# A change to a kernel

A Trainium2 kernel in raw Bass. Each change is traced through the code before it is run; then its result is given, and at the end why.

## The inputs

From the reference program:

~~~python
D_MODEL = 1024
BATCH = 1
SEQ = 1024
DEPTH = 1
N_MEM = 256
EPS = 1e-6
NEG_INF = -1e30
Q_BLOCK = 128
MLA_HEADS = 8
MLA_NOPE = 64
MLA_ROPE = 32
MLA_V = 64
MLA_Q_RANK = 256
MLA_KV_RANK = 128
ROPE_THETA = 10000.0
NSA_HEADS = 8
NSA_KV_GROUPS = 2
NSA_HD = 64
CMP_LEN = 32
CMP_STRIDE = 16
CMP_HIDDEN = 128
SLC_LEN = 64
SLC_TOPK = 16
WIN = 512
FORCE_SCORE = 1e9
REL_BUCKETS = 32
REL_MAX_EXACT = 16
REL_MAX_DIST = 512
MEM_HEADS = 4
MEM_HD = 64
N_EXPERTS = 32
TOP_K = 4
D_FF = 1024
SWIGLU_LIMIT = 7.0
SWIGLU_ALPHA = 1.702
MOE_BLOCK = 128
D_MIX = MLA_HEADS * MLA_V + NSA_HEADS * NSA_HD
IN_SPLIT_SIZES = (MLA_Q_RANK, MLA_KV_RANK, MLA_ROPE, NSA_HEADS * NSA_HD) + (NSA_KV_GROUPS * NSA_HD,) * 6 + (3 * NSA_HEADS,)
IN_COLS = sum(IN_SPLIT_SIZES)
kernel_name = "hymba_mla_nsa_t5bias_memxattn_gptoss_moe"
~~~

## The kernel

This version passes the check below. Parts that the changes do not touch are left out, as marked.

~~~python
from contextlib import ExitStack
import numpy as np
import concourse.bass as bass
from concourse import mybir
F32 = mybir.dt.float32
U32 = mybir.dt.uint32
I32 = mybir.dt.int32
ALU = mybir.AluOpType
ACT = mybir.ActivationFunctionType
AX = mybir.AxisListType
P = 128
D = 1024
S = 1024
NT = S // P
KD = D // P
EPS = 1e-6
NEG = -1e30
HM, NOPE, ROPE, VD = 8, 64, 32, 64
QK = NOPE + ROPE
QR, KVR = 256, 128
HN, G, HD = 8, 2, 64
HPG = HN // G
CMP_LEN, CMP_STRIDE, CMP_HID = 32, 16, 128
NCMP = (S - CMP_LEN) // CMP_STRIDE + 1
WIN = 512
BUCKETS, MAX_EXACT, MAX_DIST = 32, 16, 512
N_MEM, MH, MHD = 256, 4, 64
NE, TOPK, FF = 32, 4, 1024
# ... lines 29 to 32 left out
C_KC, C_VC, C_KS, C_VS, C_KW, C_VW, C_GT = 928, 1056, 1184, 1312, 1440, 1568, 1696
REV = S + P
PASS = 256
NPASS = NE + (S * TOPK - NE) // PASS
NOBODY = 1 << 20
CAP = S
CREDIT = 8
# ... lines 40 to 43 left out
    def __init__(self, eng, sem, turn=0, per=0):
        self.eng, self.sem, self.base, self.per, self.n = eng, sem, turn * per, per, 0
# ... lines 46 to 51 left out
def bcast(ap, shape):
    return ap.to_broadcast(shape)
# ... lines 54 to 57 left out
def add_tools(nc, e, ctx):
    e.sb = lambda n, s, d=F32: ctx.enter_context(nc.sbuf_tensor(n, s, d))
    e.sems, e.plain_sems = [], []
    def sem(name):
        e.sems.append(nc.alloc_semaphore(name=name))
        return e.sems[-1]
    def dma_sem(name):
        e.plain_sems.append(nc.alloc_semaphore(name=name))
        return e.plain_sems[-1]
# ... lines 67 to 69 left out
    e.dma_sem = dma_sem
    ctx.callback(clear_all)
# ... lines 72 to 108 stand in the diff
        onehot = sb("onehot", [BUCKETS, REV])
# ... lines 110 to 120 stand in the diff
                give_credit(pool, e.sems)
            @block.sync
            def _(sp):
                sp.dma_start(onehot[:, :], e.c_onehot).then_inc(s_in, 16)
                sp.dma_start(negrow[:, :], e.c_negrow).then_inc(s_in, 16)
                sp.dma_start(negwin[:, :], e.c_negwin).then_inc(s_in, 16)
                sp.dma_start(ident[:, :], e.c_ident).then_inc(s_in, 16)
                sp.dma_start(bgu[:, :], e.b_gate_up[0]).then_inc(s_in, 16)
                sp.wait_ge(s_tab, CREDIT + 1)
# ... lines 130 to 139 stand in the diff
                dve.wait_ge(s_in, CREDIT + 16 * 6)
                for k, neg in enumerate((negrow, negwin)):
                    dve.wait_ge(s_rows, CREDIT + k + 1)
                    dve.tensor_tensor(rev[:, k, :].rearrange("h (c n) -> h c n", c=3), ps[0:HN + 1, 0:3, 0:REV // 3],
                                      neg[:, :].rearrange("h (c n) -> h c n", c=3), ALU.add).then_inc(s_rowsum, 1)
                dve.wait_ge(s_rows, CREDIT + 3)
                dve.tensor_copy(e.bgT[:, :, :].rearrange("p (b j) n -> p b j n", b=4),
                                ps[:, 4:8, 0:4 * NE].rearrange("p b (j n) -> p b j n", n=NE)).then_inc(s_rowsum, 1)
            @block.tensor
            def _(pe):
                pe.wait_ge(s_in, CREDIT + 16 * 6)
                for k in range(2):
                    if k:
                        pe.wait_ge(s_rowsum, CREDIT + 1)
                    for c in range(3):
                        mm = pe.matmul(ps[0:HN + 1, c, 0:REV // 3], table[:, :], onehot[:, c * (REV // 3):(c + 1) * (REV // 3)],
                                       start=True, stop=True)
                    mm.then_inc(s_rows, 1)
                for half in range(2):
                    for j in range(8):
                        n = half * 8 + j
                        mm = pe.transpose(ps[:, 4 + n // 4, (n % 4) * NE:(n % 4 + 1) * NE],
                                          bgu[:, 2 * P * j + half:2 * P * (j + 1):2], ident[0:NE, 0:NE])
                mm.then_inc(s_rows, 1)
def stage_project(nc, e):
    with ExitStack() as ctx:
        sb, sem, ps = add_tools(nc, e, ctx)
        def pair(name, shape):
            return [sb(name + str(b), shape) for b in range(2)]
# ... lines 169 to 176 stand in the diff
        hT = pair("hT_a", [P, KD, P])
        pr = pair("pr", [P, IN_COLS])
        st1 = pair("st1", [P, 14])
        cn = pair("cn", [P, 384])
        cT = pair("cT", [P, 3, P])
        qk = pair("qk", [P, 2 * HM, QK])
# ... lines 183 to 188 left out
        qkT = pair("qkT", [QK, 2 * HM, P])
        nT = pair("nT", [P, 8, P])
        s_ssq, s_std, s_xn, s_xT, s_hT = (sem("a_" + n) for n in ("ssq", "std", "xn", "xT", "hT"))
        s_pr, s_prA, s_prD, s_st1, s_std1, s_cn, s_cT, s_cTd = (sem("a_" + n) for n in ("proj", "projA", "projD", "st1", "std1", "cn", "cT", "cTd"))
# ... lines 193 to 205 stand in the diff
                        pool.dma_start(x[b][:, :], e.x[0, bass.ds((2 * u + b) * P, P), :]).then_inc(s_x, 16)
                    pool.wait_ge(s_qk, CREDIT + 2 * u)
                    hold(pool, e.pool_passed)
                    for b in range(2):
# ... lines 210 to 215 stand in the diff
                        t = 2 * u + b
# ... lines 217 to 238 left out
            def _(act):
# ... lines 240 to 280 left out
            def _(dve):
                dve.memset(eps[:, :], EPS).then_inc(s_eps, 1)
                dve.wait_ge(e.project_in, 16 * N_PROJECT)
                with dve.Fori(0, NT // 2) as u:
# ... lines 285 to 331 left out
                    for b in range(2):
                        t = 2 * u + b
                        dve.wait_ge(s_up, CREDIT + t + 1)
                        kv = ps[:, 4 * b + 2:4 * b + 4, :].rearrange("p c (n d) -> p c n d", d=NOPE + VD)
                        ch(dve.tensor_copy(qk[b][:, HM:, 0:NOPE].rearrange("p (c n) d -> p c n d", c=2), kv[:, :, :, 0:NOPE]))
                        dve.tensor_copy(v_m[b][:, :, :].rearrange("p (c n) d -> p c n d", c=2), kv[:, :, :, NOPE:]).then_inc(s_upD, 1)
# ... lines 338 to 340 left out
                        dve.tensor_reduce(st2[b][:, :], sqk, AX.X, ALU.add).then_inc(s_st2, 1)
                    for b in range(2):
                        t = 2 * u + b
                        dve.wait_ge(s_std2, CREDIT + t + 1)
# ... lines 345 to 351 stand in the diff
                        x1, x2 = qk[b][:, :, NOPE:NOPE + 16], qk[b][:, :, NOPE + 16:]
                        cos, sin = (bcast(trig[b][:, a:a + 16].unsqueeze(1), [P, 16, 16]) for a in (0, 16))
# ... lines 354 to 357 left out
                        dve.tensor_tensor(x2, ra[b][:, 2, :, :], ra[b][:, 3, :, :], ALU.add).then_inc(s_qk, 1)
# ... lines 359 to 365 left out
            def _(pe):
                pe.wait_ge(e.project_in, 16 * N_PROJECT)
                with pe.Fori(0, NT // 2) as u:
# ... lines 369 to 400 left out
                    for b in range(2):
# ... lines 402 to 404 left out
                        for j in range(8):
                            src = nq[b][:, j * P:(j + 1) * P] if j < 6 else pr[b][:, C_KC + (j - 6) * P:C_KC + (j - 5) * P]
# ... lines 407 to 415 left out
def stage_compress(nc, e):
    with ExitStack() as ctx:
        sb, sem, ps = add_tools(nc, e, ctx)
        ident = sb("ident_c", [P, P])
# ... lines 420 to 425 left out
        gk = sb("gk", [P, HD])
        eps = sb("eps_c", [P, 1])
# ... lines 428 to 430 left out
        sq = sb("sq_c", [NCMP, G, HD])
        st = sb("st_c", [NCMP, G])
        kT = sb("kT_c", [HD, G, NCMP])
        s_in, s_ps, s_dv, s_act, s_out = (sem("c_" + n) for n in ("in", "pe", "dve", "act", "stored"))
        with nc.Block() as block:
            @block.gpsimd
            def _(pool):
                give_credit(pool, e.sems)
            @block.sync
            def _(sp):
                sp.dma_start(ident[:, :], e.c_ident).then_inc(s_in, 16)
                sp.dma_start(gk[:, :], e.g_k_nsa[0].partition_broadcast(P)).then_inc(s_in, 16)
                for i in range(2):
                    for g in range(G):
                        sp.dma_start(kcT[:, i, g, :], e.d_cn[i, g * HD:(g + 1) * HD, :]).then_inc(s_in, 16)
                for i, (a, b, c) in enumerate(((e.cmp_k_w1, e.cmp_k_w2, e.cmp_k_pos), (e.cmp_v_w1, e.cmp_v_w2, e.cmp_v_pos))):
                    sp.dma_start(w1[:, i, :, :], a[0].rearrange("l d f -> d l f")).then_inc(s_in, 16)
                    sp.dma_start(w2[:, i, :], b[0]).then_inc(s_in, 16)
                    sp.dma_start(pos[:, i, :], c[0]).then_inc(s_in, 16)
                sp.wait_ge(s_dv, CREDIT + 11)
                sp.dma_start(e.d_ck.rearrange("g d n -> d g n"), kT[:, :, :]).then_inc(s_out, 16)
                sp.dma_start(e.d_cv.rearrange("g n d -> n g d"), cc[:, G:, :]).then_inc(s_out, 16)
                sp.wait_ge(s_out, CREDIT + 32)
# ... lines 454 to 477 left out
            def _(act):
                for i in range(2):
                    act.wait_ge(s_dv, CREDIT + 4 + 2 * i)
                    act.activation(hid[:, i, :], u[:, i, :], ACT.Gelu_apprx_tanh).then_inc(s_act, 1)
                act.wait_ge(s_dv, CREDIT + 9)
                act.activation(st[:, :], st[:, :], ACT.Sqrt, bias=eps[0:NCMP, 0:1], scale=1.0 / HD).then_inc(s_act, 1)
# ... lines 484 to 486 left out
                def step(ins):
                    ins.then_inc(s_dv, 1)
                    n[0] += 1
                    dve.wait_ge(s_dv, CREDIT + n[0])
# ... lines 491 to 510 left out
def stage_attend(nc, e):
# ... lines 512 to 526 left out
    with ExitStack() as ctx:
        sb, sem, ps = add_tools(nc, e, ctx)
        plain = e.dma_sem
        ident = sb("ident_t", [P, P])
# ... lines 531 to 533 left out
        kn = sb("kn", [P, 2, 2, S])
# ... lines 535 to 544 left out
        s_c, s_gate, s_set = plain("t_const"), plain("t_gates"), plain("t_set")
# ... lines 546 to 568 left out
        with nc.Block() as block:
            @block.gpsimd
            def _(pool):
                pool.memset(sc[:, :, :, :], 0.0).then_inc(s_set, 1)
            @block.sync
            def _(sp):
# ... lines 575 to 601 left out
                sp.dma_start(ident[:, :], e.c_ident).then_inc(s_c, 16)
                sp.wait_ge(e.rev_copied, 16)
                sp.dma_start(mstrip[:, :], e.bias_rows(0, HN, 0, S)).then_inc(s_c, 16)
                sp.dma_start(cvalid[:, :], e.c_cvalid).then_inc(s_c, 16)
                load_mla(0)
# ... lines 607 to 612 stand in the diff
                        load_nsa(hp + 2)
# ... lines 614 to 619 left out
            def _(pe):
# ... lines 621 to 727 left out
            def _(dve):
                n = [0]
                def step(ins):
                    ins.then_inc(s_dch, 1)
                    n[0] += 1
                    dve.wait_ge(s_dch, n[0])
# ... lines 734 to 749 left out
                def copies(u, g):
                    for h in range(2):
                        if not by_scalar(h, g) and g < TURNS[u + 1] - TURNS[u]:
                            dst, src = copy_probs(dve, u, h, g)
# ... lines 754 to 792 left out
def stage_memory(nc, e):
    with ExitStack() as ctx:
        sb, sem, ps = add_tools(nc, e, ctx)
# ... lines 796 to 880 stand in the diff
        g_q, rb, iota, ebase = sb("g_q", [P, MHD]), sb("rb", [P, NE]), sb("iota", [P, NE]), sb("ebase", [P, NE])
        eps = sb("eps_x", [P, 1])
        tok = sb("tok", [P, NT, TOPK, 2], U32)
        x, y, h3 = e.x3, sb("y_x", [P, 2, D]), sb("h3_x", [P, 2, D])
# ... lines 885 to 889 left out
        pr, pT = sb("pr_x", [P, MH, N_MEM]), sb("pT_x", [P, 2 * MH, P])
        mx, rs = sb("mx_x", [P, NT, MH]), sb("rs_x", [P, NT, MH])
        o, oT = sb("o_x", [P, MH, MHD]), sb("oT_x", [P, 2, P])
        lg, m8, i8, i8f = sb("lg", [P, NT, NE]), sb("m8", [P, NT, 8]), sb("i8", [P, NT, 8], U32), sb("i8f", [P, NT, 8])
# ... lines 894 to 907 stand in the diff
        with nc.Block() as block:
            @block.sync
            def _(sp):
                def load(k):
                    if k >= 2:
                        sp.wait_ge(m["yT"], C + k - 1)
                    sp.dma_start(y[:, k % 2, :], e.d_y[k * P:(k + 1) * P, :]).then_inc(s_y[k % 2], 16)
                    sp.dma_start(x[:, k % NX, :], e.x[0, k * P:(k + 1) * P, :]).then_inc(s_x[k % NX], 16)
                load(0)
# ... lines 917 to 930 stand in the diff
                                 (ebase[:, :], e.c_ebase.partition_broadcast(P)),
                                 (tok[:, :, :, :], e.c_tok.rearrange("(t p) k o -> p t k o", p=P))):
# ... lines 933 to 939 stand in the diff
                        sp.dma_start(e.d_h3[c * P:(c + 1) * P, :], h3[:, c % 2, :]).then_inc(s_h3st[c % 2], 16)
                for i in range(2):
                    sp.wait_ge(s_h3st[i], C + 16 * (NT // 2))
            @block.gpsimd
            def _(pool):
                give_credit(pool, e.sems)
                pool.memset(e.cnt[:, :], 0.0).then_inc(s_set, 1)
                pool.memset(eps[:, :], EPS).then_inc(s_set, 1)
                pool.wait_ge(s_rest, C + 16 * N_REST)
                for d in range(NT):
                    pool.wait_ge(m["slot"], C + d + 1)
                    for k in range(TOPK):
                        pool.indirect_dma_start(out=e.d_tok, out_offset=bass.IndirectOffsetOnAxis(ap=slot[:, d, k:k + 1], axis=0),
                                                in_=tok[:, d, k, :], in_offset=None).then_inc(s_sc, 16)
                pool.wait_ge(s_sc, 64 * NT)
            @block.scalar
            def _(act):
                n = [0]
                def step(ins):
                    ins.then_inc(s_ak, 1)
                    n[0] += 1
                    act.wait_ge(s_ak, C + n[0])
# ... lines 962 to 968 left out
                for t in range(NT + DEEP - 1):
# ... lines 970 to 982 left out
                    if b is not None:
                        act.wait_ge(m["mx"], C + b + 1)
                        for j in range(MH):
                            act.activation(pr[:, j, :], ps[:, 4 + j % 2, (j // 2) * N_MEM:(j // 2 + 1) * N_MEM], ACT.Exp, bias=mx[:, b, j:j + 1],
                                           accum_out=rs[:, b, j:j + 1]).then_inc(m["p"], 1)
# ... lines 988 to 992 left out
            def _(dve):
                n = [0]
                def step(ins):
                    ins.then_inc(s_dv, 1)
                    n[0] += 1
                    dve.wait_ge(s_dv, C + n[0])
# ... lines 999 to 1002 left out
                def turned(dst, src, gain):
# ... lines 1004 to 1008 left out
                def normed_y(k):
                    wait("ssy", k)
                    step(dve.reciprocal(sy[:, k, :], sy[:, k, :]))
                    dve.tensor_tensor(halves(y[:, k % 2, :]), halves(y[:, k % 2, :]), bcast(sy[:, k, :].unsqueeze(2), [P, 2, 512]), ALU.mult).then_inc(m["yn"], 1)
# ... lines 1013 to 1019 stand in the diff
                    if a is not None:
                        wait("yT", a)
                        turned(yT[:, :, :], ps[:, 0:2, :], g_o[:, :]).then_inc(m["yTd"], 1)
                    if b is not None:
# ... lines 1024 to 1026 left out
                        dve.tensor_reduce(sq4[:, b, :], qsq[:, :, :], AX.X, ALU.add).then_inc(m["qsum"], 1)
# ... lines 1028 to 1039 left out
                        dve.tensor_scalar(gs[:, d, 0:1], m8[:, d, 0:1], -1.0, None, ALU.mult).then_inc(m["gx"], 1)
# ... lines 1041 to 1088 left out
                    if d is not None:
                        wait("bd", d)
                        dve.tensor_tensor(halves(x[:, d % NX, :]), ps[:, 2:4, :], halves(x[:, d % NX, :]), ALU.add).then_inc(m["x3"], 1)
                    if c is not None:
                        wait("mo", c)
                        dve.tensor_tensor(halves(x[:, c % NX, :]), ps[:, 0:2, :], halves(x[:, c % NX, :]), ALU.add).then_inc(m["x2"], 1)
                    if a is not None:
                        wait("h2T", a)
                        turned(h2T[:, :, :], ps[:, 2:4, :], g_m[:, :]).then_inc(m["h2Td"], 1)
# ... lines 1098 to 1103 stand in the diff
                        dve.scalar_tensor_tensor(h3[:, c % 2, :], x[:, c % NX, :], s2[:, c:c + 1], g_e[:, :], ALU.mult, ALU.mult).then_inc(m["h3"], 1)
            @block.tensor
            def _(pe):
                def wait(name, k, per=1):
                    if k is not None and k >= 0:
                        pe.wait_ge(m[name], C + per * (min(k, NT - 1) + 1))
# ... lines 1110 to 1117 left out
                pe.wait_ge(s_first, C + 16 * N_FIRST)
                for t in range(NT + DEEP - 1):
# ... lines 1120 to 1123 left out
                        turn(y[:, a % 2, :], 0).then_inc(m["yT"], 1)
                    if b is not None:
# ... lines 1126 to 1132 stand in the diff
                        wait("p", t - 2, MH)
                        turn(h3[:, d % 2, :], 4).then_inc(m["h3T"], 1)
                    if a is not None:
                        wait("yTd", a)
# ... lines 1137 to 1147 stand in the diff
                        wait("yTd", t)
                        wait("x2", t - 3)
                        for j in range(2 * MH):
                            mm = pe.transpose(ps[:, j // 4, (j % 4) * P:(j % 4 + 1) * P], pr[:, j // 2, (j % 2) * P:(j % 2 + 1) * P], ident[:, :])
# ... lines 1152 to 1189 left out
                            mm = pe.matmul(ps[:, 2 + c2, :], gmT[:, :], bdown[:, c2 * 512:(c2 + 1) * 512], start=True, stop=True)
                        mm.then_inc(m["bd"], 1)
# ... lines 1192 to 1197 stand in the diff
                        wait("h2", a)
                        wait("x3", t - 3)
                        turn(h2[:, :], 2).then_inc(m["h2T"], 1)
def stage_plan(nc, e):
    with ExitStack() as ctx:
        sb, sem, ps = add_tools(nc, e, ctx)
# ... lines 1204 to 1206 left out
        plan = sb("plan_f", [P, 4], I32)
        s_in, s_dv, s_out = sem("p_in"), sem("p_dve"), sem("p_out")
        with nc.Block() as block:
            @block.gpsimd
            def _(pool):
                give_credit(pool, e.sems)
            @block.sync
            def _(sp):
                sp.dma_start(iota[:, :], e.c_iota.partition_broadcast(P)).then_inc(s_in, 16)
                sp.dma_start(pidx[:, :], e.c_pidx).then_inc(s_in, 16)
                sp.wait_ge(s_dv, CREDIT + 25)
                sp.dma_start(e.d_plan.rearrange("(p n) -> p n", n=4), plan[:, :]).then_inc(s_out, 16)
                sp.wait_ge(s_out, CREDIT + 16)
                sp.dma_start(e.plan[:, :], e.d_plan.rearrange("(o n) -> o n", o=1)).then_inc(s_out, 16)
                sp.wait_ge(s_out, CREDIT + 32)
            @block.vector
            def _(dve):
                n = [0]
                def step(ins):
                    ins.then_inc(s_dv, 1)
                    n[0] += 1
                    dve.wait_ge(s_dv, CREDIT + n[0])
# ... lines 1229 to 1252 left out
def stage_experts(nc, e):
    with ExitStack() as ctx:
        sb, sem, ps = add_tools(nc, e, ctx)
        NCH = 4
# ... lines 1257 to 1263 stand in the diff
        gg, ss, uu = (sb(n, [P, 2, PASS]) for n in ("gg", "ss", "uu"))
        aT = sb("aT", [P, JD, PASS])
        ys = sb("ys_e", [P, 2, D])
        s_id, s_src, s_dst, s_xT, s_xTc, s_xset = (sem("e_" + n) for n in
            ("ident", "source_rows", "target_rows", "rowsT", "rowsT_copied", "rows_set"))
        s_x, s_st = e.dma_sem("e_rows"), e.dma_sem("e_stored")
        s_wg = [sem(f"e_wg{c}") for c in range(NCH)]
        s_wd = [sem(f"e_wd{c}") for c in range(NCH)]
# ... lines 1272 to 1274 left out
        s_yr, s_sum, s_free, s_out = [e.dma_sem(f"f_in{b}") for b in range(NCH)], e.dma_sem("f_sum"), e.dma_sem("f_read"), e.dma_sem("f_stored")
# ... lines 1276 to 1299 left out
        with nc.Block() as block:
            @block.sync
            def _(sp):
# ... lines 1303 to 1325 left out
            def _(pool):
# ... lines 1327 to 1442 left out
            def _(pe):
# ... lines 1444 to 1492 left out
def program(nc, e):
    with ExitStack() as ctx:
        keep = lambda n, s, d=F32: ctx.enter_context(nc.sbuf_tensor(n, s, d))
        e.bgT = keep("bgT", [P, 16, NE])
# ... lines 1497 to 1503 stand in the diff
        e.d_qm, e.d_km, e.d_vm = d("d_qm", [HM, QK, S]), d("d_km", [HM, QK, S]), d("d_vm", [HM, S, VD])
        e.d_qn_flat = d("d_qn", [HN, HD, S])
# ... lines 1506 to 1510 left out
        e.d_y, e.d_h3 = d("d_y", [S, D]), d("d_h3", [S, D])
        e.d_tok, e.d_ys, e.d_plan = d("d_tok", [NE * CAP, 2], U32), d("d_ys", [S * TOPK, D]), d("d_plan", [4 * P], I32)
# ... lines 1513 to 1519 stand in the diff
                memory_tiles(nc, e, lambda n, s, d=F32: memory.enter_context(nc.sbuf_tensor(n, s, d)))
                stage_setup(nc, e)
# ... lines 1522 to 1528 stand in the diff
        stage_experts(nc, e)
def shape_constants():
    dist = (S - 1) - np.arange(REV)
# ... lines 1532 to 1567 left out
    e.x, e.mem, e.g_attn_norm, e.w_in, e.g_cq, e.w_uq = (dram[n] for n in 'x mem g_attn_norm w_in g_cq w_uq'.split())
    e.g_ckv, e.w_ukv, e.g_q_mla, e.g_k_mla, e.cmp_k_pos, e.cmp_k_w1 = (dram[n] for n in 'g_ckv w_ukv g_q_mla g_k_mla cmp_k_pos cmp_k_w1'.split())
    e.cmp_k_w2, e.cmp_v_pos, e.cmp_v_w1, e.cmp_v_w2, e.g_q_nsa, e.g_k_nsa = (dram[n] for n in 'cmp_k_w2 cmp_v_pos cmp_v_w1 cmp_v_w2 g_q_nsa g_k_nsa'.split())
    e.rel_table, e.g_out_mla, e.g_out_nsa, e.w_out, e.g_mem_norm, e.g_mem_src = (dram[n] for n in 'rel_table g_out_mla g_out_nsa w_out g_mem_norm g_mem_src'.split())
    e.w_mq, e.w_mkv, e.g_mq, e.g_mk, e.w_mo, e.g_moe_norm = (dram[n] for n in 'w_mq w_mkv g_mq g_mk w_mo g_moe_norm'.split())
    e.router_w, e.router_b, e.w_gate_up, e.b_gate_up, e.w_down, e.b_down = (dram[n] for n in 'router_w router_b w_gate_up b_gate_up w_down b_down'.split())
    e.c_onehot, e.c_negrow, e.c_negwin, e.c_ident, e.c_before = (dram[n] for n in 'c_onehot c_negrow c_negwin c_ident c_before'.split())
    e.c_ones, e.c_trig, e.c_inv_d, e.c_post, e.c_post2, e.c_cvalid = (dram[n] for n in 'c_ones c_trig c_inv_d c_post c_post2 c_cvalid'.split())
# ... lines 1576 to 1580 left out
~~~

## The check

Each version is built for the chip and then run in the instruction-level simulator with its race detector on. The run must end, and the outputs must be finite and agree with the reference within bounds. A version can fail by a data race, a semaphore race, a deadlock, NaN or inf, wrong values, a read of memory that it has not written, or a refusal by the build. The simulator fills memory that was never written with NaN and refuses most reads of bytes that still belong to an earlier tile.

## Change 1, to the kernel above

~~~diff
--- before.py
+++ after.py
@@ -72,37 +72,42 @@
     e.sem = sem
     e.ps = ctx.enter_context(nc.psum_tensor("ps" + str(nc.next_id()), [P, 8, 512], F32))
     return e.sb, e.sem, e.ps
-N_MEMORY, N_PROJECT = 5, 28
+N_MEMORY, N_PROJECT = 5, 14
 def front_tiles(nc, e, keep):
     e.w_in_t, e.w_uq_t, e.w_ukv_t = keep("w_in", [P, KD, IN_COLS]), keep("w_uq", [P, 2, HM * QK]), keep("w_ukv", [P, HM * (NOPE + VD)])
     e.ident_a, e.g_x, e.g_c = keep("ident_a", [P, P]), keep("g_x", [P, KD]), keep("g_c", [P, 3])
-    e.g_qk, e.g_qn, e.g_kn = keep("g_qk", [P, 2 * HM, QK]), keep("g_qn", [P, HD]), keep("g_kn", [P, HD])
+    e.g_qk, e.g_qn, e.g_kn = keep("g_qk", [P, 2, QK]), keep("g_qn", [P, HD]), keep("g_kn", [P, HD])
     e.inv_d, e.post, e.post2 = keep("inv_d", [P, 14]), keep("post", [P, 14]), keep("post2", [P, 16])
+    e.x_t, e.trig_t = [keep("x_a" + str(b), [P, D]) for b in range(2)], [keep("trig" + str(b), [P, ROPE]) for b in range(2)]
+    e.rev = keep("rev", [HN + 1, 2, REV])
 def memory_tiles(nc, e, keep):
     e.ident_m, e.w_mkv_t, e.mem_t = keep("ident_m", [P, P]), keep("w_mkv", [P, KD, 2 * MH * MHD]), keep("m", [P, N_MEM // P, D])
     e.gx_m, e.gk_m = keep("gx_m", [P, KD]), keep("gk_m", [P, MHD])
 def load_memory(nc, e, sp):
-    for dst, src in ((e.ident_m[:, :], e.c_ident), (e.mem_t[:, :, :], e.mem[0].rearrange("(t p) d -> p t d", p=P)),
+    for dst, src in ((e.mem_t[:, :, :], e.mem[0].rearrange("(t p) d -> p t d", p=P)), (e.ident_m[:, :], e.c_ident),
                      (e.w_mkv_t[:, :, :], e.w_mkv[0].rearrange("(k p) n -> p k n", p=P)), (e.gk_m[:, :], e.g_mk[0].partition_broadcast(P))):
         sp.dma_start(dst, src).then_inc(e.memory_in, 16)
     with nc.allow_non_contiguous_dma("gain columns, once"):
         sp.dma_start(e.gx_m[:, :], e.g_mem_src[0].rearrange("(k p) -> p k", p=P)).then_inc(e.memory_in, 16)
 def load_project_weights(nc, e, sp):
+    for b in range(2):
+        sp.dma_start(e.x_t[b][:, :], e.x[0, b * P:(b + 1) * P, :]).then_inc(e.x_in, 16)
     for dst, src in ((e.ident_a[:, :], e.c_ident), (e.w_in_t[:, :, :], e.w_in[0].rearrange("(k p) n -> p k n", p=P)),
                      (e.w_uq_t[:, :, :], e.w_uq[0].rearrange("(k p) n -> p k n", p=P)), (e.w_ukv_t[:, :], e.w_ukv[0])):
         sp.dma_start(dst, src).then_inc(e.project_in, 16)
 def load_project_gains(nc, e, sp):
-    for dst, src in ((e.inv_d[:, :], e.c_inv_d.partition_broadcast(P)), (e.post[:, :], e.c_post.partition_broadcast(P)),
-                     (e.post2[:, :], e.c_post2.partition_broadcast(P)),
-                     (e.g_qn[:, :], e.g_q_nsa[0].partition_broadcast(P)), (e.g_kn[:, :], e.g_k_nsa[0].partition_broadcast(P))):
-        sp.dma_start(dst, src).then_inc(e.project_in, 16)
-    for i in range(2 * HM):
-        sp.dma_start(e.g_qk[:, i, :], (e.g_q_mla if i < HM else e.g_k_mla)[0].partition_broadcast(P)).then_inc(e.project_in, 16)
     with nc.allow_non_contiguous_dma("gain columns, once"):
         for dst, src in ((e.g_x[:, :], e.g_attn_norm[0].rearrange("(k p) -> p k", p=P)),
                          (e.g_c[:, 0:2], e.g_cq[0].rearrange("(k p) -> p k", p=P)),
                          (e.g_c[:, 2:3], e.g_ckv[0].rearrange("(k p) -> p k", p=P))):
             sp.dma_start(dst, src).then_inc(e.project_in, 16)
+    for dst, src in ((e.inv_d[:, :], e.c_inv_d.partition_broadcast(P)), (e.post[:, :], e.c_post.partition_broadcast(P)),
+                     (e.post2[:, :], e.c_post2.partition_broadcast(P)),
+                     (e.g_qn[:, :], e.g_q_nsa[0].partition_broadcast(P)), (e.g_kn[:, :], e.g_k_nsa[0].partition_broadcast(P)),
+                     (e.g_qk[:, 0, :], e.g_q_mla[0].partition_broadcast(P)), (e.g_qk[:, 1, :], e.g_k_mla[0].partition_broadcast(P))):
+        sp.dma_start(dst, src).then_inc(e.project_in, 16)
+    for b in range(2):
+        sp.dma_start(e.trig_t[b][:, :], e.c_trig[b * P:(b + 1) * P, :]).then_inc(e.trig_in, 16)
 def stage_setup(nc, e):
     with ExitStack() as ctx:
         sb, sem, ps = add_tools(nc, e, ctx)
@@ -110,11 +115,10 @@
         negrow = sb("negrow", [HN + 1, REV])
         negwin = sb("negwin", [HN + 1, REV])
         table = sb("table", [BUCKETS, HN + 1])
-        rev = sb("rev", [HN + 1, 2, REV])
+        rev = e.rev
         bgu = sb("bgu", [NE, 2 * FF])
         ident = sb("ident_s", [P, P])
         s_in, s_tab, s_rows, s_rowsum = sem("u_in"), sem("u_table"), sem("u_rows"), sem("u_row_done")
-        s_out = sem("u_rev_stored")
         with nc.Block() as block:
             @block.gpsimd
             def _(pool):
@@ -130,10 +134,10 @@
                 sp.dma_start(table[:, 0:HN], e.rel_table).then_inc(s_in, 16)
                 load_memory(nc, e, sp)
                 load_project_weights(nc, e, sp)
-                sp.wait_ge(s_rowsum, CREDIT + 2)
-                sp.dma_start(e.d_rev.rearrange("k h n -> h k n"), rev[:, :, :]).then_inc(s_out, 16)
-                load_project_gains(nc, e, sp)
-                sp.wait_ge(s_out, CREDIT + 16)
+            @block.scalar
+            def _(act):
+                act.wait_ge(s_rowsum, CREDIT + 2)
+                act.dma_start(e.d_rev.rearrange("k h n -> h k n"), rev[:, :, :]).then_inc(e.rev_stored, 16)
             @block.vector
             def _(dve):
                 dve.memset(table[:, :], 0.0).then_inc(s_tab, 1)
@@ -169,8 +173,7 @@
         w_in, w_uq, w_ukv, ident = e.w_in_t, e.w_uq_t, e.w_ukv_t, e.ident_a
         g_x, g_c, g_qk, g_qn, g_kn, inv_d, post, post2 = e.g_x, e.g_c, e.g_qk, e.g_qn, e.g_kn, e.inv_d, e.post, e.post2
         eps = sb("eps_a", [P, 1])
-        x = pair("x_a", [P, D])
-        trig = pair("trig", [P, ROPE])
+        x, trig = e.x_t, e.trig_t
         sq = sb("sq_a", [P, IN_COLS])
         st = pair("st_a", [P, 4])
         xn = pair("xn_a", [P, D])
@@ -193,13 +196,13 @@
         s_up, s_upA, s_upD, s_st2, s_std2, s_nq, s_qk, s_gt = (sem("a_" + n) for n in ("up", "upA", "upD", "st2", "std2", "nq", "qk", "gates"))
         s_oT, s_oTA, s_oTD, s_st, s_dch, s_ach = (sem("a_" + n) for n in ("outT", "outTA", "outTD", "stored", "dve_chain", "act_chain"))
         s_qkg, s_ra, s_ro, s_eps = sem("a_qkg"), sem("a_ra"), sem("a_ro"), sem("a_eps")
-        s_x, s_trig = e.dma_sem("a_x"), e.dma_sem("a_trig")
+        s_x, s_trig = e.x_in, e.trig_in
         DVE_A = 17
         with nc.Block() as block:
             @block.gpsimd
             def _(pool):
                 give_credit(pool, e.sems)
-                with pool.Fori(0, NT // 2) as u:
+                with pool.Fori(1, NT // 2) as u:
                     pool.wait_ge(s_xn, CREDIT + 2 * u)
                     hold(pool, e.pool_passed)
                     for b in range(2):
@@ -210,6 +213,7 @@
                         pool.dma_start(trig[b][:, :], e.c_trig[bass.ds((2 * u + b) * P, P), :]).then_inc(s_trig, 16)
             @block.sync
             def _(sp):
+                sp.wait_ge(e.rev_stored, 16)
                 sp.dma_start(e.d_bias.rearrange("h p n -> p h n"), bass.AP(e.d_rev.tensor, 0, [[0, P], [REV, 2 * (HN + 1)], [1, REV]])).then_inc(e.rev_copied, 16)
                 with sp.Fori(0, NT // 2) as u:
                     for b in range(2):
@@ -345,7 +349,8 @@
                         ch(dve.reciprocal(st2[b][:, :], st2[b][:, :]))
                         ch(dve.tensor_tensor(st2[b][:, :], st2[b][:, :], post2[:, :], ALU.mult))
                         ch(dve.tensor_tensor(qk[b][:, :, :], qk[b][:, :, :], bcast(st2[b][:, :].unsqueeze(2), [P, 16, QK]), ALU.mult))
-                        dve.tensor_tensor(qk[b][:, :, :], qk[b][:, :, :], g_qk[:, :, :], ALU.mult).then_inc(s_qkg, 1)
+                        qk4 = qk[b][:, :, :].rearrange("p (w h) d -> p w h d", w=2)
+                        dve.tensor_tensor(qk4, qk4, bcast(g_qk[:, :, :].unsqueeze(2), [P, 2, HM, QK]), ALU.mult).then_inc(s_qkg, 1)
                         dve.wait_ge(s_qkg, CREDIT + t + 1)
                         dve.wait_ge(s_trig, 32 * u + 32)
                         hold(dve, e.dve_passed)
@@ -607,6 +612,7 @@
                 load_nsa(0)
                 load_mla(1)
                 load_nsa(1)
+                sp.dma_start(e.w_rows[:, :, :], e.w_out[0].rearrange("(k p) n -> p k n", p=P)).then_inc(e.w_out_in, 16)
                 for hp in range(PAIRS):
                     if hp + 2 < PAIRS:
                         load_mla(hp + 2)
@@ -796,85 +802,90 @@
         MT = N_MEM // P
         ident, w, gx, gk, m = e.ident_m, e.w_mkv_t, e.gx_m, e.gk_m, e.mem_t
         eps = sb("eps_m", [P, 1])
-        mn, sq = sb("mn", [P, D]), sb("sq_m", [P, D])
-        st, sk = sb("st_m", [P, 2]), sb("sk_m", [P, MH])
-        mT = sb("mT", [P, KD, P])
-        kk = sb("kk", [P, MH, MHD])
+        mn, sq, mT = ([sb(n + str(i), s) for i in range(MT)] for n, s in (("mn", [P, D]), ("sq_m", [P, D]), ("mT", [P, KD, P])))
+        st, sk, kk = ([sb(n + str(i), s) for i in range(MT)] for n, s in (("st_m", [P, 3]), ("sk_m", [P, 2 * MH]), ("kk", [P, MH, MHD])))
         none = sb("none", [P, 2 * NE * CAP // P], U32)
-        s_pe, s_act, s_dv, s_z, s_k = (sem("m_" + n) for n in ("pe", "act", "dve", "rows_unused", "key"))
+        s_none, s_reset, s_eps, s_ssq, s_std, s_rstd, s_mn = (sem("m_" + n) for n in ("none", "rows_unused", "eps", "ssq", "std", "rstd", "mn"))
+        s_mTp, s_mT, s_kv, s_kk, s_kkT, s_kTm = (sem("m_" + n) for n in ("turned", "mT", "kv", "kk", "kk_turned", "kTm"))
+        s_k2, s_ssk, s_sdk, s_rsk, s_kn = (sem("m_" + n) for n in ("k2", "ssk", "sdk", "rsk", "kn"))
         with nc.Block() as block:
             @block.sync
             def _(sp):
-                sp.wait_ge(s_z, CREDIT + 1)
-                sp.dma_start(e.d_tok.rearrange("(p n) o -> p (n o)", p=P), none[:, :]).then_inc(s_z, 16)
-                sp.wait_ge(s_z, CREDIT + 17)
+                sp.wait_ge(s_none, CREDIT + 1)
+                sp.dma_start(e.d_tok.rearrange("(p n) o -> p (n o)", p=P), none[:, :]).then_inc(s_reset, 16)
+                load_project_gains(nc, e, sp)
+                sp.wait_ge(s_reset, CREDIT + 16)
             @block.gpsimd
             def _(pool):
                 give_credit(pool, e.sems)
-                pool.memset(none[:, :], NOBODY).then_inc(s_z, 1)
+                pool.memset(none[:, :], NOBODY).then_inc(s_none, 1)
             @block.scalar
             def _(act):
+                act.wait_ge(s_eps, CREDIT + 1)
                 act.wait_ge(e.memory_in, 16 * N_MEMORY)
                 for i in range(MT):
-                    act.wait_ge(s_dv, CREDIT + 7 * i + 1)
-                    act.activation(sq[:, :], m[:, i, :], ACT.Square, accum_out=st[:, 0:1]).then_inc(s_act, 1)
-                    act.wait_ge(s_act, CREDIT + 3 * i + 1)
-                    act.activation(st[:, 1:2], st[:, 0:1], ACT.Sqrt, bias=eps[:, 0:1], scale=1.0 / D).then_inc(s_act, 1)
-                    act.wait_ge(s_dv, CREDIT + 7 * i + 5)
-                    act.activation(sk[:, :], sk[:, :], ACT.Sqrt, bias=eps[:, 0:1], scale=1.0 / MHD).then_inc(s_act, 1)
+                    act.activation(sq[i][:, :], m[:, i, :], ACT.Square, accum_out=st[i][:, 0:1]).then_inc(s_ssq, 1)
+                for i in range(MT):
+                    act.wait_ge(s_ssq, CREDIT + i + 1)
+                    act.activation(st[i][:, 1:2], st[i][:, 0:1], ACT.Sqrt, bias=eps[:, 0:1], scale=1.0 / D).then_inc(s_std, 1)
+                for i in range(MT):
+                    act.wait_ge(s_kv, CREDIT + i + 1)
+                    act.activation(e.vmem[:, i, :, :], ps[:, 4 * i + 2, 256:512].rearrange("p (h d) -> p h d", d=MHD), ACT.Copy)
+                    act.wait_ge(s_ssk, CREDIT + i + 1)
+                    act.activation(sk[i][:, MH:], sk[i][:, 0:MH], ACT.Sqrt, bias=eps[:, 0:1], scale=1.0 / MHD).then_inc(s_sdk, 1)
             @block.vector
             def _(dve):
-                n = [0]
-                def step(ins):
-                    ins.then_inc(s_dv, 1)
-                    n[0] += 1
-                    dve.wait_ge(s_dv, CREDIT + n[0])
-                step(dve.memset(eps[:, :], EPS))
+                dve.memset(eps[:, :], EPS).then_inc(s_eps, 1)
                 dve.wait_ge(e.memory_in, 16 * N_MEMORY)
                 for i in range(MT):
-                    dve.wait_ge(s_act, CREDIT + 3 * i + 2)
-                    dve.reciprocal(st[:, 1:2], st[:, 1:2]).then_inc(s_k, 1)
-                    dve.wait_ge(s_k, CREDIT + 4 * i + 1)
-                    step(dve.tensor_scalar(mn[:, :], m[:, i, :], st[:, 1:2], None, ALU.mult))
-                    dve.wait_ge(s_pe, CREDIT + 3 * i + 1)
-                    step(dve.tensor_tensor(mT[:, :, :].rearrange("p (c n) d -> p c n d", c=2), ps[:, 0:2, :].rearrange("p c (n d) -> p c n d", d=P),
-                                           bcast(gx[:, :].rearrange("p (c n) -> p c n", c=2).unsqueeze(3), [P, 2, 4, P]), ALU.mult))
-                    dve.wait_ge(s_pe, CREDIT + 3 * i + 2)
-                    dve.tensor_copy(kk[:, :, :], ps[:, 2, 0:256].rearrange("p (h d) -> p h d", d=MHD)).then_inc(s_k, 1)
-                    dve.wait_ge(s_k, CREDIT + 4 * i + 2)
-                    step(dve.tensor_tensor(sq[:, 0:256].rearrange("p (h d) -> p h d", d=MHD), kk[:, :, :], kk[:, :, :], ALU.mult))
-                    step(dve.tensor_reduce(sk[:, :], sq[:, 0:256].rearrange("p (h d) -> p h d", d=MHD), AX.X, ALU.add))
-                    dve.wait_ge(s_act, CREDIT + 3 * i + 3)
-                    dve.reciprocal(sk[:, :], sk[:, :]).then_inc(s_k, 1)
-                    dve.wait_ge(s_k, CREDIT + 4 * i + 3)
-                    dve.tensor_tensor(kk[:, :, :], kk[:, :, :], bcast(sk[:, :].unsqueeze(2), [P, MH, MHD]), ALU.mult).then_inc(s_k, 1)
-                    dve.wait_ge(s_k, CREDIT + 4 * i + 4)
-                    step(dve.tensor_tensor(kk[:, :, :], kk[:, :, :], bcast(gk[:, :].unsqueeze(1), [P, MH, MHD]), ALU.mult))
-                    step(dve.tensor_copy(e.vmem[:, i, :, :], ps[:, 2, 256:512].rearrange("p (h d) -> p h d", d=MHD)))
-                    dve.wait_ge(s_pe, CREDIT + 3 * i + 3)
-                    step(dve.tensor_copy(e.kTm[:, :, i * P:(i + 1) * P], ps[:, 3, 0:256].rearrange("p (j n) -> p j n", n=P)))
+                    dve.wait_ge(s_std, CREDIT + i + 1)
+                    dve.reciprocal(st[i][:, 2:3], st[i][:, 1:2]).then_inc(s_rstd, 1)
+                    dve.wait_ge(s_rstd, CREDIT + i + 1)
+                    dve.tensor_scalar(mn[i][:, :], m[:, i, :], st[i][:, 2:3], None, ALU.mult).then_inc(s_mn, 1)
+                for i in range(MT):
+                    dve.wait_ge(s_mTp, CREDIT + i + 1)
+                    dve.tensor_tensor(mT[i][:, :, :].rearrange("p (c n) d -> p c n d", c=2), ps[:, 4 * i:4 * i + 2, :].rearrange("p c (n d) -> p c n d", d=P),
+                                      bcast(gx[:, :].rearrange("p (c n) -> p c n", c=2).unsqueeze(3), [P, 2, 4, P]), ALU.mult).then_inc(s_mT, 1)
+                for i in range(MT):
+                    dve.wait_ge(s_kv, CREDIT + i + 1)
+                    dve.tensor_copy(kk[i][:, :, :], ps[:, 4 * i + 2, 0:256].rearrange("p (h d) -> p h d", d=MHD)).then_inc(s_k2, 1)
+                    dve.wait_ge(s_k2, CREDIT + 2 * i + 1)
+                    dve.tensor_tensor(sq[i][:, 0:256].rearrange("p (h d) -> p h d", d=MHD), kk[i][:, :, :], kk[i][:, :, :], ALU.mult).then_inc(s_k2, 1)
+                    dve.wait_ge(s_k2, CREDIT + 2 * i + 2)
+                    dve.tensor_reduce(sk[i][:, 0:MH], sq[i][:, 0:256].rearrange("p (h d) -> p h d", d=MHD), AX.X, ALU.add).then_inc(s_ssk, 1)
+                    dve.wait_ge(s_sdk, CREDIT + i + 1)
+                    dve.reciprocal(sk[i][:, 0:MH], sk[i][:, MH:]).then_inc(s_rsk, 1)
+                    dve.wait_ge(s_rsk, CREDIT + i + 1)
+                    dve.tensor_tensor(kk[i][:, :, :], kk[i][:, :, :], bcast(sk[i][:, 0:MH].unsqueeze(2), [P, MH, MHD]), ALU.mult).then_inc(s_kn, 1)
+                    dve.wait_ge(s_kn, CREDIT + i + 1)
+                    dve.tensor_tensor(kk[i][:, :, :], kk[i][:, :, :], bcast(gk[:, :].unsqueeze(1), [P, MH, MHD]), ALU.mult).then_inc(s_kk, 1)
+                for i in range(MT):
+                    dve.wait_ge(s_kkT, CREDIT + i + 1)
+                    dve.tensor_copy(e.kTm[:, :, i * P:(i + 1) * P], ps[:, 4 * i + 3, 0:256].rearrange("p (j n) -> p j n", n=P)).then_inc(s_kTm, 1)
             @block.tensor
             def _(pe):
                 pe.wait_ge(e.memory_in, 16 * N_MEMORY)
                 for i in range(MT):
-                    pe.wait_ge(s_dv, CREDIT + 7 * i + 2)
+                    pe.wait_ge(s_mn, CREDIT + i + 1)
                     for k in range(KD):
-                        mm = pe.transpose(ps[:, k // 4, (k % 4) * P:(k % 4 + 1) * P], mn[:, k * P:(k + 1) * P], ident[:, :])
-                    mm.then_inc(s_pe, 1)
-                    pe.wait_ge(s_dv, CREDIT + 7 * i + 3)
+                        mm = pe.transpose(ps[:, 4 * i + k // 4, (k % 4) * P:(k % 4 + 1) * P], mn[i][:, k * P:(k + 1) * P], ident[:, :])
+                    mm.then_inc(s_mTp, 1)
+                for i in range(MT):
+                    pe.wait_ge(s_mT, CREDIT + i + 1)
                     for k in range(KD):
-                        mm = pe.matmul(ps[:, 2, :], mT[:, k, :], w[:, k, :], start=(k == 0), stop=(k == KD - 1))
-                    mm.then_inc(s_pe, 1)
-                    pe.wait_ge(s_dv, CREDIT + 7 * i + 6)
+                        mm = pe.matmul(ps[:, 4 * i + 2, :], mT[i][:, k, :], w[:, k, :], start=(k == 0), stop=(k == KD - 1))
+                    mm.then_inc(s_kv, 1)
+                for i in range(MT):
+                    pe.wait_ge(s_kk, CREDIT + i + 1)
                     for j in range(2):
-                        mm = pe.transpose(ps[:, 3, j * P:(j + 1) * P], kk[:, 2 * j:2 * j + 2, :].rearrange("p h d -> p (h d)"), ident[:, :])
-                    mm.then_inc(s_pe, 1)
+                        mm = pe.transpose(ps[:, 4 * i + 3, j * P:(j + 1) * P], kk[i][:, 2 * j:2 * j + 2, :].rearrange("p h d -> p (h d)"), ident[:, :])
+                    mm.then_inc(s_kkT, 1)
 def stage_mix(nc, e):
     with ExitStack() as ctx:
         sb, sem, ps = add_tools(nc, e, ctx)
         NX = NT
         ident, before, ones = sb("ident_x", [P, P]), sb("before", [P, P]), sb("ones", [P, P])
-        w_out, w_mq = sb("w_out", [P, KD, D]), sb("w_mq", [P, KD, MH * MHD])
+        w_out, w_mq = e.w_rows, sb("w_mq", [P, KD, MH * MHD])
         w_mo, rw = sb("w_mo", [P, 2, D]), sb("rw", [P, KD, NE])
         bdown = sb("bdown", [NE, D])
         g_o, g_m, g_e = sb("g_o", [P, KD]), sb("g_m", [P, KD]), sb("g_e", [P, D])
@@ -894,14 +905,14 @@
         g4, gs, hot, tmp = e.g4, sb("gs", [P, NT, 2]), sb("hot", [P, TOPK, NE]), sb("tmp", [P, TOPK, NE])
         mask, gm, gmT, where = sb("mask", [P, NE]), sb("gm", [P, NE]), sb("gmT", [NE, P]), sb("where", [P, NE])
         slf, slot = sb("slf", [P, NT, TOPK]), sb("slot", [P, NT, TOPK], U32)
-        s_first, s_wout, s_rest, s_set = sem("x_first"), sem("x_wout"), sem("x_rest"), sem("x_set")
+        s_first, s_wmq, s_wmo, s_rest, s_set = sem("x_first"), sem("x_wmq"), sem("x_wmo"), sem("x_rest"), sem("x_set")
         s_y, s_x = [sem(f"x_y{i}") for i in range(2)], [sem(f"x_x{i}") for i in range(NX)]
         s_h3st = [sem(f"x_h3_stored{i}") for i in range(2)]
         s_sc, s_dv, s_ak = e.dma_sem("x_scattered"), sem("x_dve"), sem("x_act")
         m = {n: sem("x_m_" + n) for n in ("yn yT yTd o1 x1 h2 h2T h2Td q qsum qd qT qTd s mx p pT pTc O on oT oTd mo x2 h3 h3T h3Td lg gx g4 "
                                           "msk rk gmT slot bd x3 ssy ss1 qn ss2").split()}
         C = CREDIT
-        N_FIRST, N_REST = 2, 14
+        N_FIRST, N_REST = 5, 9
         DEEP = 4
         def tiles_of(t):
             return [k if 0 <= k < NT else None for k in (t, t - 1, t - 2, t - 3)]
@@ -917,14 +928,14 @@
                 sp.dma_start(ident[:, :], e.c_ident).then_inc(s_first, 16)
                 with nc.allow_non_contiguous_dma("gain columns, once"):
                     for dst, src in ((g_o[:, 0:4], e.g_out_mla[0].rearrange("(k p) -> p k", p=P)),
-                                     (g_o[:, 4:8], e.g_out_nsa[0].rearrange("(k p) -> p k", p=P))):
-                        sp.dma_start(dst, src).then_inc(s_rest, 16)
-                    sp.dma_start(g_m[:, :], e.g_mem_norm[0].rearrange("(k p) -> p k", p=P)).then_inc(s_first, 16)
-                sp.dma_start(w_out[:, :, :], e.w_out[0].rearrange("(k p) n -> p k n", p=P)).then_inc(s_wout, 16)
-                for dst, src in ((w_mq[:, :, :], e.w_mq[0].rearrange("(k p) n -> p k n", p=P)),
-                                 (g_q[:, :], e.g_mq[0].partition_broadcast(P)),
-                                 (w_mo[:, :, :], e.w_mo[0].rearrange("(k p) n -> p k n", p=P)),
-                                 (g_e[:, :], e.g_moe_norm[0].partition_broadcast(P)),
+                                     (g_o[:, 4:8], e.g_out_nsa[0].rearrange("(k p) -> p k", p=P)),
+                                     (g_m[:, :], e.g_mem_norm[0].rearrange("(k p) -> p k", p=P))):
+                        sp.dma_start(dst, src).then_inc(s_first, 16)
+                sp.dma_start(g_q[:, :], e.g_mq[0].partition_broadcast(P)).then_inc(s_first, 16)
+                sp.dma_start(w_mq[:, :, :], e.w_mq[0].rearrange("(k p) n -> p k n", p=P)).then_inc(s_wmq, 16)
+                load(1)
+                sp.dma_start(w_mo[:, :, :], e.w_mo[0].rearrange("(k p) n -> p k n", p=P)).then_inc(s_wmo, 16)
+                for dst, src in ((g_e[:, :], e.g_moe_norm[0].partition_broadcast(P)),
                                  (rw[:, :, :], e.router_w[0].rearrange("(k p) n -> p k n", p=P)), (bdown[:, :], e.b_down[0]),
                                  (before[:, :], e.c_before), (ones[:, :], e.c_ones),
                                  (rb[:, :], e.router_b[0].partition_broadcast(P)), (iota[:, :], e.c_iota.partition_broadcast(P)),
@@ -933,7 +944,7 @@
                     sp.dma_start(dst, src).then_inc(s_rest, 16)
                 for t in range(NT + DEEP - 1):
                     a, b, c, d = tiles_of(t)
-                    if t + 1 < NT:
+                    if 1 <= t < NT - 1:
                         load(t + 1)
                     if c is not None:
                         sp.wait_ge(m["h3"], C + c + 1)
@@ -1013,7 +1024,6 @@
                 dve.wait_ge(s_set, C + 2)
                 normed_y(0)
                 dve.wait_ge(s_first, C + 16 * N_FIRST)
-                dve.wait_ge(s_rest, C + 16 * N_REST)
                 step(dve.tensor_scalar(g_q[:, :], g_q[:, :], MHD ** -0.5, None, ALU.mult))
                 for t in range(NT + DEEP - 1):
                     a, b, c, d = tiles_of(t)
@@ -1098,6 +1108,8 @@
                     if c is not None:
                         wait("ss2", c)
                         step(dve.reciprocal(s2[:, c:c + 1], s2[:, c:c + 1]))
+                        if c == 0:
+                            dve.wait_ge(s_rest, C + 16 * N_REST)
                         if c >= 2:
                             dve.wait_ge(s_h3st[c % 2], C + 16 * (c // 2))
                             wait("h3T", c - 2)
@@ -1126,7 +1138,7 @@
                         wait("h2Td", b)
                         wait("oTd", t - 3)
                         if b == 0:
-                            pe.wait_ge(s_rest, C + 16 * N_REST)
+                            pe.wait_ge(s_wmq, C + 16)
                         project(h2T, w_mq, slice(0, MH * MHD), 6).then_inc(m["q"], 1)
                     if d is not None:
                         wait("h3", d)
@@ -1137,11 +1149,13 @@
                         wait("h2Td", t - 1)
                         wait("x3", t - 4)
                         if a == 0:
-                            pe.wait_ge(s_wout, C + 16)
+                            pe.wait_ge(e.w_out_in, 16)
                         project(yT, w_out, slice(0, 512), 2)
                     if d is not None:
                         wait("h3Td", d)
                         wait("gmT", d - 1)
+                        if d == 0:
+                            pe.wait_ge(s_rest, C + 16 * N_REST)
                         project(h3T, rw, slice(0, NE), 7).then_inc(m["lg"], 1)
                     if c is not None:
                         wait("p", c, MH)
@@ -1192,6 +1206,8 @@
                     if c is not None:
                         wait("oTd", c)
                         wait("pTc", c)
+                        if c == 0:
+                            pe.wait_ge(s_wmo, C + 16)
                         project(oT, w_mo, slice(0, 512), 0, n=2)
                         project(oT, w_mo, slice(512, 1024), 1, n=2).then_inc(m["mo"], 1)
                     if a is not None:
@@ -1257,7 +1273,7 @@
         JD = FF // P
         ident = sb("ident_e", [P, P])
         wg = sb("wg", [P, NCH, KD, 512])
-        wd = sb("wd", [P, NCH, 2, D])
+        wd = e.w_rows[:, :, :].rearrange("p (c k) n -> p c k n", k=2)
         src, dst = sb("src", [P, 2, 2], U32), sb("dst", [P, 2, 2], U32)
         xg, xT = sb("xg", [P, 2, D]), sb("xT_e", [P, KD, PASS])
         bias = sb("bias", [P, 16])
@@ -1497,7 +1513,6 @@
         e.kTm = keep("kTm", [P, 2, N_MEM])
         e.vmem = keep("vmem", [P, N_MEM // P, MH, MHD])
         e.cnt = keep("cnt", [P, NE])
-        e.plan = keep("plan", [1, 4 * P], I32)
         e.pe_passed = e.act_passed = e.dve_passed = e.pool_passed = e.sp_passed = ctx.enter_context(nc.semaphore("passed"))
         d = lambda n, s, t=F32: nc.dram_tensor(n, s, t, kind="Internal").ap()
         e.d_rev = d("d_rev", [2, HN + 1, REV])
@@ -1513,7 +1528,8 @@
         e.d_bias = d("d_bias", [2 * (HN + 1), P, REV])
         e.rev_copied = ctx.enter_context(nc.semaphore("rev_copied"))
         e.bias_rows = lambda k, h, c0, w: bass.AP(e.d_bias.tensor, (k * (HN + 1) + h) * P * REV + c0 + P - 1, [[REV - 1, P], [1, w]])
-        e.memory_in, e.project_in = ctx.enter_context(nc.semaphore("memory_in")), ctx.enter_context(nc.semaphore("project_in"))
+        e.memory_in, e.project_in, e.rev_stored, e.x_in, e.trig_in = (ctx.enter_context(nc.semaphore(n)) for n in
+                                                                      ("memory_in", "project_in", "rev_stored", "x_in", "trig_in"))
         with ExitStack() as front:
             front_tiles(nc, e, lambda n, s, d=F32: front.enter_context(nc.sbuf_tensor(n, s, d)))
             with ExitStack() as memory:
@@ -1522,7 +1538,9 @@
                 stage_memory(nc, e)
             stage_project(nc, e)
         stage_compress(nc, e)
+        e.w_rows, e.w_out_in = keep("w_rows", [P, KD, D]), ctx.enter_context(nc.semaphore("w_out_in"))
         stage_attend(nc, e)
+        e.plan = keep("plan", [1, 4 * P], I32)
         e.x3, e.g4 = keep("x3", [P, NT, D]), keep("g4", [P, NT, TOPK])
         stage_mix(nc, e)
         stage_plan(nc, e)
~~~

### Trace

1. Hunks in order.
- `N_PROJECT` goes 28 to 14. `g_qk` shrinks to [P,2,QK]. `x_t`, `trig_t` and `rev` join the front tiles.
- Loads are reordered. Tiles 0 and 1 of x load in setup on `x_in`; trig loads in memory on `trig_in`.
- Setup: the `rev` store moves to the scalar queue with `rev_stored`.
- Project: the pool loop starts at 1, sync waits `rev_stored`, and the gain multiply uses a 4-D view.
- Attend: loads `w_rows` on `w_out_in`.
- Memory: two buffers per tile, PSUM banks 4i..4i+3, and one semaphore per step.
- Mix: `s_first` 5, `s_wmq`, `s_wmo`, `s_rest` 9, and `load(1)` earlier.
- Experts: `wd` becomes a view of `w_rows`.
- Program: `plan` is allocated later, with new semaphores.

2. Counts.
- `project_in`: 4 in `load_project_weights`, then 3 columns + 5 + 2 gains = 10, giving 14.
- `memory_in`: 4 + 1 = 5.
- `s_first`: ident, two g_o halves, g_m, g_q = 5.
- `s_rest`: g_e, rw, bdown, before, ones, rb, iota, ebase, tok = 9.
- Setup `s_in` still receives 6. Every constant matches.

3. Can `rev` be lost or read early? Scalar waits `s_rowsum, CREDIT + 2`, which follows both adds. ScalarE may issue hardware-generated DMAs. `rev` now lives in the front scope, so memory scratch cannot overlay it. Sync in project waits `e.rev_stored, 16` before reading `d_rev`, and that also precedes release of the front tiles. `rev_stored` is outside `e.sems`, so it gets no credit, and 16 is the right value.

4. Prefetched x and trig. Trip 0 consumers of trig wait `32 * u + 32` = 32, met by the two front loads. The pool loop runs u = 1, 2, 3. At u=1 it waits `s_xn` at CREDIT+2, after both trip 0 tiles are normalised, then overwrites x; trig follows `s_qk` at CREDIT+2. DVE at u=1 waits 64, and at u=3 waits 128: 32 + 3·32 = 128. The x wait and the body of `hold` are left out. Total x increments per trip are unchanged.

5. Gain multiply. `qk4` is [P,2,8,96] and `g_qk.unsqueeze(2)` is broadcast to the same shape. Index 0 holds the q gain for heads 0..7 and index 1 the k gain for 8..15, as before. Partition plus three free dimensions is also the form of the mT multiply. `project_in` is awaited at 16·14 by DVE first.

6. Memory chains, i=0.
- Scalar squares into `sq[0]`, and `s_ssq` +1 is awaited before Sqrt.
- DVE waits `s_std` +1, writes `st[0][:, 2:3]`, and waits `s_rstd` before using it as scalar. The self-wait is needed, since the Trainium skill's VectorE page says the pipeline drain does not protect a same-engine read after write.
- TensorE waits `s_mn` +1 and writes banks 0 and 1. DVE reads them after `s_mTp` +1.
- The matmul waits `s_mT` +1 and writes bank 2.
- For i=1 the banks are 4, 5 and 6, with waits at +2.
- `s_k2` is incremented twice per tile, with waits at 2i+1 and 2i+2: 1, 2, 3, 4.
- Scalar waits `s_ssk`, DVE waits `s_sdk`, then `s_rsk`, `s_kn`, and raises `s_kk`.
- Transposes write bank 4i+3, copied out after `s_kkT`.

7. Is there a cycle? Scalar finishes both Sqrt steps before waiting `s_kv`. DVE produces both mn, then both mT, and TensorE follows the same order. Scalar at i=1 waits `s_ssk` +2; DVE at i=1 needs only `s_kv` +2 and its own chain, and `s_sdk` +1 at i=0 comes from scalar before that. No cycle.

8. Do two engines touch one PSUM bank at once? After `s_kv` at i+1, scalar reads `ps[:, 4 * i + 2, 256:512]` and DVE reads `ps[:, 4 * i + 2, 0:256]`, both waiting only for that value. At i=0 DVE may still be on mT for i=1, but nothing orders the two reads; at i=1 likewise. The Trainium skill's PSUM page counts even two reads by different engines on one bank × quadrant as a collision on silicon. Columns are disjoint and neither access writes, so no value depends on the order. A detector that pairs a write with another access finds nothing; one that pairs any two bank accesses finds this. The printed text does not settle which, so this stays the open risk.

9. Writes against those reads: bank 4i+2 is written only by its matmul group before `s_kv`. Bank 6 work runs beside bank 2 reads, and bank 3 transposes follow `s_kk`. No write overlaps a read in a bank.

10. Unwaited last updates: the `s_kTm` increments have no waiter, and the `vmem` copy has no increment. Scalar's later Sqrt is awaited through `s_sdk`. The last `s_kTm` increment and the semaphore clear meet only at the block's end; setup's third `s_rowsum` increment has the same form and stays unwaited, which indicates that the block end drains engines. The `clear_all` body is left out.

11. `s_none` and `s_reset`: the memset gives +1, sync waits CREDIT+1, then the DMA alone raises `s_reset` to CREDIT+16, awaited before the block ends. The gain loads target front tiles, which outlive this stage.

12. Mix loads. `load(0)` and `load(1)` take no wait (k<2). The loop at t=1 issues load(2), waiting yT at C+1, and t=6 issues load(7). Tiles 0..7 load once each.

13. Moved waits in mix.
- DVE scales g_q after `s_first`, which now covers g_q and both g_o halves.
- DVE's first g_e read is c=0, t=2, after `s_rest`. rb, iota and ebase serve stage d, from t=3, behind that wait.
- TensorE: w_mq at b=0 waits `s_wmq`; w_out at a=0 waits `w_out_in`; w_mo at c=0 waits `s_wmo`; rw at d=0 waits `s_rest`, which precedes the bdown matmul later in the body. Pool still waits `s_rest` before tok.

14. `w_rows` is allocated after compress, loaded once in attend, and read in mix after its semaphore. Experts reload it after mix and plan blocks. The view "(c k)" with k=2 is [P,4,2,D], the old `wd` shape, 32768 bytes.

15. Space.
- Front is now 84,956 bytes per partition.
- Memory adds 25,376 plus 28,764 and kept tiles 6,272, about 145 KB in all.
- Project changes by rev +9216, g_qk −5376, plan −2048: +1792 net.
- Attend grows by 32768 − 2048 = 30,720. Its tile list is left out, so that total cannot be formed. Mix and experts only move equal bytes.

16. Weighing: counts, shapes and moved waits close. The riskiest access is the scalar read of bank 4i+2 beside the DVE read; the line that closes its data is `act.wait_ge(s_kv, CREDIT + i + 1)`, which, with DVE's own wait on `s_kv`, puts the matmul's write before both reads. Attend space is second. The forecast is a pass, with a bank-conflict report the likeliest alternative.

Verdict before the run: it passes the check (chance of passing: 70 in 100).

### Result

The version failed with a data race.

~~~text
PsumBankConflict: PSUM bank conflict (core 0): Activation READ(ps146) and the earlier DVE READ(ps146) both use PSUM bank 2, partitions 0-31, and nothing orders them: the earlier instruction is DVE instruction #12 and engine Activation is only synchronized with DVE instructions through #10.
Prior Instruction I-221 : DVE TensorCopy wait:S[m_kv]>=9 out=[dt.float32@kk0_set:[[256, 128], [1, 256]]] in=[dt.float32@ps146_set+1024:[[4096, 128], [1, 256]]]  update:S[m_k2]++1
Current Instruction I-197 : ACT Activation wait:S[m_kv]>=9 out=[dt.float32@vmem_set:[[512, 128], [1, 256]]] in=[dt.float32@ps146_set+1280:[[4096, 128], [1, 256]], 0, 1, 0] func=ActivationFunctionType.Copy 
~~~

## Trying a fix

Step 8 found this fault: at i=0 the Activation Copy (I-197, offset 1280) and the DVE TensorCopy (I-221, offset 1024) both read bank 2 of ps146 after only `m_kv` >= 9. A wait on `s_k2` must put the DVE read first, for either `i`.

~~~diff
--- before.py
+++ after.py
@@ -831,4 +831,5 @@
                 for i in range(MT):
                     act.wait_ge(s_kv, CREDIT + i + 1)
+                    act.wait_ge(s_k2, CREDIT + 2 * i + 1)
                     act.activation(e.vmem[:, i, :, :], ps[:, 4 * i + 2, 256:512].rearrange("p (h d) -> p h d", d=MHD), ACT.Copy)
                     act.wait_ge(s_ssk, CREDIT + i + 1)
~~~

`s_k2` reaches CREDIT + 1 and CREDIT + 3 when the two `kk` copies finish, so each scalar read of banks 2 and 6 follows the DVE read. The square's uncounted increment comes after the copy's, since DVE waits between them. The copy needs only `s_kv`, so no cycle arises, and no space is added. A fault in the later stages, which the failing run may never have reached, is the main risk. Chance of passing: 82 in 100.

The patched version stopped with an error in the simulator.

~~~text
RuntimeError: Attempt to update semaphore #105 x_in in software dma but it must start at 0 and instead its value is 32
~~~

### A second try, on top of the first

The bank conflict is gone, so the first cause was right; a fault it hid now shows. `load_project_weights` has the sync queue raise `x_in` by 16 for each of two tiles, so it stands at 32. In project `s_x` is that same semaphore, and the pool loop, now from 1, issues its first software DMA on it; that DMA requires a start at 0. Moving the first tiles to `sp` set this off. `trig_in` has the same slip through `load_project_gains`. The repair must make the pool queue the first and only raiser of both. Issuing the early loads from `pool`, in setup and in memory, does so and keeps the left-out `s_x` waits as they are; a second semaphore would likely need those changed.

~~~diff
--- before.py
+++ after.py
@@ -91,6 +91,4 @@
         sp.dma_start(e.gx_m[:, :], e.g_mem_src[0].rearrange("(k p) -> p k", p=P)).then_inc(e.memory_in, 16)
 def load_project_weights(nc, e, sp):
-    for b in range(2):
-        sp.dma_start(e.x_t[b][:, :], e.x[0, b * P:(b + 1) * P, :]).then_inc(e.x_in, 16)
     for dst, src in ((e.ident_a[:, :], e.c_ident), (e.w_in_t[:, :, :], e.w_in[0].rearrange("(k p) n -> p k n", p=P)),
                      (e.w_uq_t[:, :, :], e.w_uq[0].rearrange("(k p) n -> p k n", p=P)), (e.w_ukv_t[:, :], e.w_ukv[0])):
@@ -107,6 +105,4 @@
                      (e.g_qk[:, 0, :], e.g_q_mla[0].partition_broadcast(P)), (e.g_qk[:, 1, :], e.g_k_mla[0].partition_broadcast(P))):
         sp.dma_start(dst, src).then_inc(e.project_in, 16)
-    for b in range(2):
-        sp.dma_start(e.trig_t[b][:, :], e.c_trig[b * P:(b + 1) * P, :]).then_inc(e.trig_in, 16)
 def stage_setup(nc, e):
     with ExitStack() as ctx:
@@ -124,4 +120,6 @@
             def _(pool):
                 give_credit(pool, e.sems)
+                for b in range(2):
+                    pool.dma_start(e.x_t[b][:, :], e.x[0, b * P:(b + 1) * P, :]).then_inc(e.x_in, 16)
             @block.sync
             def _(sp):
@@ -820,4 +818,6 @@
                 give_credit(pool, e.sems)
                 pool.memset(none[:, :], NOBODY).then_inc(s_none, 1)
+                for b in range(2):
+                    pool.dma_start(e.trig_t[b][:, :], e.c_trig[b * P:(b + 1) * P, :]).then_inc(e.trig_in, 16)
             @block.scalar
             def _(act):
~~~

Both semaphores lie outside `e.sems`, get no credit, and stand at 0 when the pool queue first raises them. Two early loads still add 32 to each, so `32 * u + 32` and the total of 128 hold. The tiles live in the front scope, so no space changes. The risk is that the simulator's account of software DMAs does not carry over from one block to the next, or that a stage after project holds another fault. Chance of passing: 77 in 100.

The patched version passed the check.

The passing run shows both stops gone: the first try cures the bank conflict and the second the semaphore's start value; neither was run on a chip. No run tested the `trig_in` edits alone. "must make the pool queue the first and only raiser" is too strong: the message asks for a start at 0 of a semaphore in software DMA, and issuing the loop's loads from `sp` too would leave no software DMA on either. `32 * u + 32` is printed for trig; the x waits are left out. The first try's "must put the DVE read first" is too strong as well, since either order of the two reads would do. Its "The copy needs only `s_kv`" is incomplete for i = 1: that copy also stands behind VectorE's wait on `s_sdk` at `CREDIT + 1`, which ScalarE supplies in its trip i = 0, so no cycle follows. Given up: overlap of the bank's two reads, and the early x and trig loads on `sp`.

## Why change 1 failed

Two engines that use one PSUM bank in the same partitions need an order even if both read, and even on disjoint columns. The check says so here, and the PSUM page cited in step 8 gives the rule per bank × quadrant. Before the change VectorE copied `vmem` with `step(...)`, so one in-order queue kept both reads of the bank apart.

A chip would be harmed if the reads overlap, which the two waits on `s_kv` leave possible: that page measured read against read raising `PSUM_COLLISION`, mostly with wrong data. This kernel was not run on one.

The second rule: a semaphore must stand at 0 when a software DMA first uses it. The message says so, and the Trainium skill's DMA page asks for a dedicated semaphore that is 0 at first use. Before the change the printed x and trig loads of the project stage were all issued by `pool`, on `e.dma_sem("a_x")` and `e.dma_sem("a_trig")`.

The trace in hindsight. Step 8 found the exact pair and quoted both column ranges, then excused it: "no value depends on the order". The page that it cited counts reads against reads as collisions, with wrong data for the readers. Step 8 also left the detector's rule open; the result shows that a PSUM bank conflict is reported as a data race. The two waits on `s_kv` in the diff, with no semaphore from one reader to the other, showed the unordered pair before the run. Step 9 then compared only writes with reads, and step 16 treated the matmul's order before both reads as enough.

Step 4 missed the second fault. It counted the increments of x and trig but did not ask which queue raises each semaphore first. The diff showed it: the early loads go through `sp`, the loop's loads through `pool`, and `s_x, s_trig = e.x_in, e.trig_in` joins them. The check stopped at the bank conflict first, so this showed only once that was gone.

Step 1 is wrong on two details that stopped nothing: the diff makes one buffer for each of the two tiles, not two per tile, and `s_k2` serves two steps.

Step 7 is incomplete: for i = 1 VectorE also waits `s_sdk` at `CREDIT + 2`. No cycle follows, because ScalarE supplies it once `s_ssk` reaches `CREDIT + 2`.

The attend space named second stopped nothing: the failing version itself was built and reached the race detector, and the patched version passed.

To carry over. When a PSUM access moves to another engine, list every other access to that bank and quadrant and demand an order between each pair on different engines, reads of disjoint columns included. Two waits on the same producer semaphore order neither reader against the other. When a DMA moves to another queue, or anything else starts to raise its semaphore, also check that its semaphore still stands at 0 when a software DMA first uses it; matching counts do not show that.
